# A change to a kernel

A Trainium2 kernel in Tile. Each change is traced through the code before it is run; then its result is given, and at the end why.

## The inputs

From the reference program:

~~~python
D_MODEL = 1024
BATCH = 1
SEQ = 256
DEPTH = 1
CHUNK = 64
D_MIX = 2 * D_MODEL
SSD_WIDTH = D_MIX // 2
SSD_HEAD_DIM = 64
SSD_HEADS = SSD_WIDTH // SSD_HEAD_DIM
SSD_GROUPS = 2
SSD_HPG = SSD_HEADS // SSD_GROUPS
SSD_STATE = 128
SSD_CONV = 4
SSD_CONV_CH = SSD_WIDTH + 2 * SSD_GROUPS * SSD_STATE
SC_WIDTH = D_MIX - SSD_WIDTH
SC_GROUP_DIM = 64
SC_GROUPS = SC_WIDTH // SC_GROUP_DIM
SC_CONV = 3
IN_COLS = SSD_WIDTH + SSD_CONV_CH + SSD_HEADS + 3 * SC_WIDTH
N_EXPERT_GROUPS = 4
EXPERTS_PER_GROUP = 8
N_EXPERTS = N_EXPERT_GROUPS * EXPERTS_PER_GROUP
TOP_K_IN_GROUP = 2
D_FF_EXPERT = D_MODEL // 2
EXPERT_BLOCK = 128
EPS = 1e-6
D_MIX_2 = D_MODEL
D_LRU = D_MIX_2 // 2
LRU_BLOCKS = 8
LRU_BLOCK = D_LRU // LRU_BLOCKS
CONV_WIDTH = 4
LRU_C = 8.0
GLA_HEADS = 4
GLA_DV = (D_MIX_2 - D_LRU) // GLA_HEADS
GLA_DK = GLA_DV // 2
GLA_K = GLA_HEADS * GLA_DK
GLA_V = GLA_HEADS * GLA_DV
GATE_RANK = 16
GATE_TAU = 16.0
D_FF = ((8 * D_MODEL // 3 + 255) // 256) * 256
def setup_inputs(seed=0):
    out = dict(first_inputs(seed))
    for name, value in second_inputs(seed + 1).items():
        if name != "x":
            out[name + "_2"] = value
    return out
def setup_inputs(seed=0):
    import zlib
    import numpy as np
    out = dict(_drawn_inputs(seed))
    spreads = {}
    factors = {'norm1_2': 2.931,
     'lru_ba_2': 42.729,
     'lru_bi_2': 33.63,
     'gla_b_alpha_2': 8.0,
     'gla_norm_2': 6.733,
     'norm2_2': 4.272,
     'final_norm_2': 7.755,
     'conv_b_2': 4.27}
    for name, (base, spread) in spreads.items():
        noise = np.random.default_rng([zlib.crc32(name.encode()), seed]).standard_normal(out[name].shape)
        drawn = base * np.exp(spread * noise) if base else spread * noise
        out[name] = __import__('jax').numpy.asarray(drawn.astype(out[name].dtype))
    for name, factor in factors.items():
        out[name] = (out[name] * factor).astype(out[name].dtype)
    return out
~~~

## The kernel

This version passes the check below. Parts that the changes do not touch are left out, as marked.

~~~python
from collections import deque
from contextlib import ExitStack
import concourse.bass as bass
import concourse.tile as tile
from concourse import mybir
from concourse._compat import with_exitstack
F32 = mybir.dt.float32
F32R = mybir.dt.float32r
I32 = mybir.dt.int32
BF16 = mybir.dt.bfloat16
AF = mybir.ActivationFunctionType
ALU = mybir.AluOpType
AX = mybir.AxisListType
PSUM = bass.MemoryType.PSUM
D = 1024
T = 256
NE = 32
CAP = 32
EPS = 1e-6
# ... lines 20 to 27 stand in the diff
EPOOL = ()
HTT = (250, 250, 251, 256)
NF = 22
MAGIC = float(0x5F3759DF)
LOG1P = (1.0, -0.4999990165233612, 0.3332996368408203, -0.24954134225845337, 0.1967593878507614,
# ... lines 33 to 43 left out
def kernel_body(ctx: ExitStack, tc: tile.TileContext, *aps, dbg=None, stage=9):
    nc = tc.nc
    A = dict(zip(_INS, aps))
    out = aps[len(_INS)]
    V, S, P, G = nc.vector, nc.scalar, nc.tensor, nc.gpsimd
    def dump(name, t):
        if dbg and name in dbg:
            nc.sync.dma_start(dbg[name], t)
    const = ctx.enter_context(tc.tile_pool(name="const", bufs=1, reuse_waits="tile"))
    ring = ctx.enter_context(tc.tile_pool(name="ring", bufs=RING))
# ... lines 54 to 60 stand in the diff
    h = big.tile([128, 2, D], F32, name="h")
    nc.sync.dma_start(h[:, 0, :], x_in[:, 0, :])
    nc.scalar.dma_start(h[:, 1, :], x_in[:, 1, :])
    iot = work.tile([128, 128], I32, name="iot")
    G.iota(iot, pattern=[[1, 128]], base=0, channel_multiplier=-1)
    ident = const.tile([128, 128], F32, name="ident")
    V.tensor_scalar(ident, iot, 0.0, None, op0=ALU.is_equal)
    identb = const.tile([128, 128], BF16, name="identb")
    V.tensor_scalar(identb, iot, 0.0, None, op0=ALU.is_equal)
    after = const.tile([128, 128], BF16, name="after")
    V.tensor_scalar(after, iot, 0.0, -1.0e30, op0=ALU.is_lt, op1=ALU.mult)
# ... lines 72 to 74 left out
    V.tensor_scalar(strict, iot, 0.0, None, op0=ALU.is_gt)
# ... lines 76 to 117 left out
            return ring.tile(shape, F32, name="raw", tag="raw")
# ... lines 119 to 147 left out
    G.iota(wfirst, pattern=[[-1, NE]], base=NE, channel_multiplier=0, allow_small_or_imprecise_dtypes=True)
    slots = const.tile([128, 128], F32, name="slots")
    G.iota(slots, pattern=[[1, 128]], base=-FAR, channel_multiplier=0, allow_small_or_imprecise_dtypes=True)
# ... lines 151 to 156 left out
    wa2 = const.tile([128, 4, 64], F32, name="wa2")
    wi2 = const.tile([128, 4, 64], F32, name="wi2")
# ... lines 159 to 182 left out
    def rsqrt_of(v, y, tmp, steps=3):
        V.tensor_scalar(tmp.bitcast(I32), v.bitcast(I32), 1, None, op0=ALU.logical_shift_right)
# ... lines 185 to 189 left out
    HALF = [(a, n, slice(n * 512, (n + 1) * 512)) for a in range(2) for n in range(2)]
    def rstd_chain(v, y, t):
        V.tensor_scalar(t.bitcast(I32), v.bitcast(I32), 1, None, op0=ALU.logical_shift_right)
# ... lines 193 to 199 left out
    def to_channels(src, tiles, hi, lo, quarters=((0, 0), (0, 1), (1, 0), (1, 1))):
# ... lines 201 to 211 left out
    def across_mm(dg, dst, p):
        P.matmul(p, ones, dg.rearrange("p a b -> p (a b)"), start=True, stop=True)
        S.activation(dst, p, AF.Copy)
# ... lines 215 to 218 left out
    def row_products(po, i, n, act, w, held, hold, order, done=None):
# ... lines 220 to 222 left out
        for a, j in order:
            ts, ns = slice(a * 128, (a + 1) * 128), slice(j * 512, (j + 1) * 512)
            for m, ((yh, yl), (wh, wl)) in enumerate(held):
                end = i == n - 1 and m == len(held) - 1
                P.matmul(po[a, j], yh[:, ts], wh[:, 0, ns], start=(i == 0), stop=False)
                P.matmul(po[a, j], yh[:, ts], wl[:, 0, ns], start=False, stop=False)
                P.matmul(po[a, j], yl[:, ts], wh[:, 0, ns], start=False, stop=end)
# ... lines 230 to 235 left out
        def tensor_tensor(self, *args, **kw):
            self.op = args, kw
# ... lines 238 to 240 left out
    def hilo(src, shape, bufs=4):
# ... lines 242 to 246 left out
        S.activation(hv, src, AF.Copy)
        lo_on[0].tensor_tensor(lv, src, hv.bitcast(F32), op=ALU.subtract)
        return hv, lv
    def stacked(dst, src, n):
        S.activation(dst[:n], src, AF.Copy)
        V.tensor_tensor(dst[32:32 + n], src, dst[:n].bitcast(F32), op=ALU.subtract)
# ... lines 253 to 257 left out
    cur = [0]
    def at(i, f, *args):
        due.setdefault(i, []).append((f, args))
    def later(n, f, *args):
        at(cur[0] + n, f, *args)
    pre = {}
    def at_pre(i, f, *args):
        pre.setdefault(i, []).append((f, args))
    def later_pre(n, f, *args):
        at_pre(cur[0] + n, f, *args)
    def run_units(units, ahead=2, ready=(), pool=lambda i: False):
        n = len(units)
        ready = list(ready)
        while len(ready) < min(ahead, n):
            ready.append(units[len(ready)][0]())
        prev = None
        for i in range(n):
            cur[0] = i
            lo_on[0] = G if pool(i + ahead) else V
            for f, args in pre.pop(i, []):
                f(*args)
            if len(ready) <= i + ahead < n:
                ready.append(units[i + ahead][0]())
            res = units[i][1](ready[i])
            ready[i] = None
            if prev:
                prev()
            for f, args in due.pop(i, []):
                f(*args)
            prev = (lambda f=units[i][2], r=res: f(r)) if units[i][2] else None
        lo_on[0] = V
        cur[0] = n
        if prev:
            prev()
        while due or pre:
            cur[0] = min([*due, *pre])
            for f, args in pre.pop(cur[0], []) + due.pop(cur[0], []):
                f(*args)
    def log1p_steps(u, acc):
        return [lambda: V.tensor_scalar(acc, u, LOG1P[-1], None, op0=ALU.mult)] + [
            lambda c=c: V.scalar_tensor_tensor(acc, acc, c, u, op0=ALU.add, op1=ALU.mult) for c in LOG1P[-2::-1]]
    def softplus_parts(x, dst, u):
        S.activation(u, x, AF.Abs)
        S.activation(u, u, AF.Exp, scale=-1.0)
        for f in log1p_steps(u, dst):
            f()
    def conv_taps(dst, o, w, n):
        S.activation(dst, o, AF.Copy, scale=w(n - 1))
# ... lines 306 to 308 left out
    wg, wu, wd = A["w_gate"][0], A["w_up"][0], A["w_down"][0]
    EW, EP = {}, {}
    eloads = deque([(0, "g"), (0, "u")])
    for e in range(1, NE):
# ... lines 313 to 318 stand in the diff
        src = (wg if m == "g" else wu)[e].rearrange("(k p) c -> p k c", p=128)
        for t, k0, n in parts:
            nc.sync.dma_start(t, src[:, k0:k0 + n, :])
            for i in range(0, n, 2):
                EP[e, (0 if m == "g" else 4) + (k0 + i) // 2] = t[:, i:i + 2, :]
    def load_expert():
        if eloads:
            e, m = eloads.popleft()
# ... lines 327 to 332 stand in the diff
                more_raw(None, 0)
        elif not (skip and skip.pop()):
            load_next2()
    wo2, wfi, wfo = A["w_out_2"][0], A["w_ffn_in_2"][0], A["w_ffn_out_2"][0]
    skip = [1, 1, 0, 0]
    R2 = {}
    loads2 = deque([("kq", 1024), ("lx", 0), ("v", 1536), ("lg", 512), ("g", 2048), (("wo", 0), 0), (("wo", 1), 0)])
    for c in range(11):
        loads2.append((("fi", c), 0))
# ... lines 342 to 344 left out
    def load_next2():
        if loads2:
            nm, c0 = loads2.popleft()
            if nm[0] == "wo":
                R2[nm] = raw_rows(wo2, 4 * nm[1])
            elif nm[0] == "fo":
                R2[nm] = raw_rows(wfo, 4 * nm[1], min(4, NF - 4 * nm[1]))
            elif nm[0] == "fi":
                t = R2[nm] = raw_tile([128, 8, 2, 256])
# ... lines 354 to 356 left out
            elif nm == "kq":
                t = R2[nm] = raw_tile([128, 8, 512])
                for c in (256, 0):
                    nc.sync.dma_start(t[:, :, c:c + 256], wcols("w_in_2", c0 + c, 256))
            else:
                R2[nm] = raw_cols("w_in_2", c0)
    def piece_split(e, j):
        src = EP[e, j] if (e, j) in EP else EW[e, "g" if j < 4 else "u"][:, 2 * (j % 4):2 * (j % 4) + 2, :]
        return hilo(src, (2, 512))
# ... lines 366 to 372 left out
    pend = deque([("bc", 2048), ("xs0", 1024), ("xs1", 1536),
                  ("c0", 3600), ("v0", 4624), ("b0", 2576), ("c1", 4112), ("v1", 5136), ("b1", 3088),
                  ("z0", 0), ("z1", 512), (2, None), (3, None), (0, None), (1, None)])
# ... lines 376 to 383 left out
    with ExitStack() as pp:
        psp = pp.enter_context(tc.tile_pool(name="psA0", bufs=1, space=PSUM, reuse_waits="tile"))
# ... lines 386 to 388 left out
        S.activation(small.tile([128, 1], F32, name="one"), ones[:, 0:1], AF.Sqrt)
        sq4, v, y = [small.tile([128, 2, 2], F32, name="sq4")] + [small.tile([128, 2], F32, name=n) for n in "vy"]
        for a, n, ns in HALF:
            if n:
                V.scalar_tensor_tensor(xn[:, a, ns], h[:, a, ns], 1.0, h[:, a, ns], op0=ALU.mult, op1=ALU.mult,
                                       accum_out=sq4[:, a, n:n + 1])
            else:
                S.activation(xn[:, a, ns], h[:, a, ns], AF.Square, accum_out=sq4[:, a, n:n + 1])
        V.tensor_tensor(v, sq4[:, :, 0], sq4[:, :, 1], op=ALU.add)
        V.tensor_scalar(v, v, 1.0 / D, EPS, op0=ALU.mult, op1=ALU.add)
        t = small.tile([128, 2], F32, name="t")
# ... lines 400 to 402 left out
        V.tensor_tensor(t, y, y, op=ALU.mult)
        V.tensor_tensor(t, t, v, op=ALU.mult)
        V.scalar_tensor_tensor(y, t, 1.5, y, op0=ALU.add, op1=ALU.mult)
        for a, n, ns in HALF:
            V.scalar_tensor_tensor(xn[:, a, ns], h[:, a, ns], y[:, a:a + 1], gmix[:, ns], op0=ALU.mult, op1=ALU.mult)
        keep_warm(psp, 9)
        early = []
        for i, q in enumerate(A_MAJOR):
            to_channels([xn[:, a, :] for a in range(2)],
                        lambda a, n: psp.tile([128, 4, 128], F32, name="tp", tag="tp", bufs=4), hnh, hnl, [q])
            if i in (0, 3):
                lo_on[0] = V if i else G
                early.append(hilo(R["bc"][:, :, len(early) * 128:len(early) * 128 + 128], (8, 128)))
    ps = psum_a.enter_context(tc.tile_pool(name="psA", bufs=1, space=PSUM, reuse_waits="tile"))
    sums = ps.tile([64, T], F32, name="sums")
    def col_unit(src, c0, after, m=128, tag="mm"):
        def sp():
            return hilo(src()[:, :, c0:c0 + m], (8, m))
        def mm(w):
            o = ps.tile([128, T], F32, name="mm", tag=tag, bufs={"mm": 3, "op": 2, "pp": 2}.get(tag, 1))
            for k in range(8):
                mm3(o[:m], w[0][:, k, :], w[1][:, k, :], hnh[:, k, :], hnl[:, k, :], k == 0, k == 7)
            return o
        return sp, mm, after
# ... lines 427 to 432 left out
    def narrow_unit(src, after, tag="mm"):
        def mm(w):
            o = ps.tile([128, T], F32, name="mm", tag=tag, bufs=3 if tag == "mm" else 1)
# ... lines 436 to 493 left out
    def after_xbc(dst, t):
        def f(o):
            acc = work.tile([128, T], F32, name="cacc", bufs=2)
# ... lines 497 to 624 left out
    def src(nm):
        return lambda: R[nm]
    gains = []
    units = [col_unit(src("bc"), t * 128, after_xbc(bc[:, t, :], 8 + t)) for t in range(4)]
# ... lines 629 to 657 left out
    def split_rows(m, g):
# ... lines 659 to 665 left out
        js = slice(4 * g, 4 * g + 4)
        src = (xs, sc)[m][:, js, :]
        S.activation(yhi[m][:, js, :], src, AF.Copy)
        V.tensor_tensor(ylo[m, g], src, yhi[m][:, js, :].bitcast(F32), op=ALU.subtract)
    held = []
    def add_rows(a, n):
        ns = slice(n * 512, (n + 1) * 512)
        V.tensor_tensor(h[:, a, ns], h[:, a, ns], po[a, n], op=ALU.add)
# ... lines 674 to 678 left out
    def route(a, n=None):
# ... lines 680 to 687 left out
        pt = ps.tile([128, 4, 128], F32, name="tp", tag=("mm", "tp", "mm", "yp")[2 * a + n], bufs=(3, 1, 3, 1)[2 * a + n])
# ... lines 689 to 693 left out
        else:
            S.activation(d, pt, AF.Copy)
    def row_unit(k, i):
        def sp():
            return hilo(R[k // 4][:, k % 4:k % 4 + 1, :], (1, D))
        def mm(w):
            if i == 0:
                for a, n, tag, bufs in ((0, 0, "acb", 2), (0, 1, "acb", 2), (1, 0, "yp", 1), (1, 1, "mm", 3)):
# ... lines 702 to 706 left out
        return sp, mm, None
    korder = list(range(8, 16)) + list(range(8))
    units += [row_unit(k, i) for i, k in enumerate(korder)]
    at(46, lambda: load_parts(*odd[0], [(work.tile([128, 4, 512], F32, name="rawx", tag="sc"), 0, 4)]))
    at(53, lambda: load_parts(*odd[0], [(work.tile([128, 2, 512], F32, name="rawx", tag="scc"), 4, 2),
                                        (big.tile([128, 2, 512], F32, name="rawx", tag="gain", bufs=2), 6, 2)]))
    first, early = early, []
    for j in range(2):
        at(len(units) - 3 + j, lambda j=j: early.append(piece_split(0, j)))
    at(48, lambda: S.activation(small.tile([128, 1], F32, name="one"), ones[:, 0:1], AF.Sqrt))
    run_units(units, ready=first)
    ss = small.tile([128, 2], F32, name="ss")
    L = [ROUTED[a] for a in range(2)]
    keep_warm(ps, WARM, "tp")
    pa.close()
    dump("h1", h)
# ... lines 723 to 725 left out
    def block2_consts():
        lam = cols2[:, c_lam:c_lam + 4]
        t1_, t2_ = [small.tile([128, 4], F32, name=f"lam{i}") for i in range(2)]
# ... lines 729 to 732 left out
        gains.append(gain_rows("final_norm", nc.gpsimd))
        V.tensor_tensor(gc, cols2[:, c_fn:c_fn + 8], cols2[:, c_n1:c_n1 + 8], op=ALU.mult)
    moe = ExitStack()
    mo = moe.enter_context(tc.tile_pool(name="mo", bufs=1, reuse_waits="tile"))
# ... lines 737 to 742 left out
    mx = mx_stack.enter_context(tc.tile_pool(name="mx", bufs=1, reuse_waits="tile"))
    mr_stack = ExitStack()
    more_raw(mr_stack.enter_context(tc.tile_pool(name="mr", bufs=1, reuse_waits="tile")), 2)
# ... lines 746 to 748 left out
    for a in range(2):
        G.tensor_tensor(xn[:, a, :], h[:, a, :], gains[0], op=ALU.mult)
    sq = mx.tile([128, D], F32, name="sq", tag="xse0")
    for a in range(2):
# ... lines 753 to 758 stand in the diff
    S.activation(small.tile([128, 1], F32, name="one"), ones[:, 0:1], AF.Exp)
    put_off = PutOff()
    lo_on[0] = put_off
    early.append(piece_split(0, 3))
    lo_on[0] = V
    def rstd():
        V.reciprocal(rs, t)
        G.tensor_tensor(t, rs, rs, op=ALU.mult)
        G.tensor_tensor(t, t, v, op=ALU.mult)
        G.tensor_scalar(t, t, -0.5, 1.5, op0=ALU.mult, op1=ALU.add)
        G.tensor_tensor(rs, rs, t, op=ALU.mult)
        for n in range(2):
            for a in range(2):
                x = xn[:, a, n * 512:(n + 1) * 512]
                S.activation(x, x, AF.Copy, scale=rs[:, a:a + 1])
# ... lines 774 to 817 left out
    V.tensor_tensor(d, m2, m1, op=ALU.subtract)
    for a in range(2):
        S.activation(ex[:, a, :], ex[:, a, :], AF.Exp, scale=rs[:, a:a + 1], accum_out=gw[:, a, :])
        S.activation(d[:, a, :], d[:, a, :], AF.Exp, scale=rs[:, a:a + 1])
    S.activation(small.tile([128, 1], F32, name="one"), ones[:, 0:1], AF.Silu)
# ... lines 823 to 828 left out
        V.tensor_scalar(g1, d, 1.0, None, op0=ALU.add)
        V.tensor_tensor(g1, g1, gw, op=ALU.mult)
        V.reciprocal(g1, g1)
        V.tensor_tensor(g2, g1, d, op=ALU.mult)
# ... lines 833 to 837 left out
    with ExitStack() as pp:
        OT, OG, CT = {}, {}, {}
        def slots_of(g):
            o = mx.tile([128, 2, 128], F32, name="oh", bufs=1)
# ... lines 842 to 845 left out
        def slots_back(g):
            o = mx.tile([128, 2, 128], F32, name="ohg", bufs=1)
# ... lines 848 to 851 left out
        def slots_turn(g):
# ... lines 853 to 855 left out
            c = mx.tile([128, 2, 128], F32R, name="ct")
            S.activation(c, p, AF.Copy)
# ... lines 858 to 860 left out
            gs = mx.tile([128, 1], F32, name="gs", bufs=2)
# ... lines 862 to 865 left out
        HS, SG = {}, {}
        def gather(g, hf):
            if g == 0:
                p = ps.tile([128, 4, 128], F32, name="gp", tag="mm", bufs=3)
# ... lines 870 to 876 left out
            ks = slice(4 * hf, 4 * hf + 4)
            if hf == 0:
                XS[g] = mx.tile([128, 8, 256], F32R, name="xse", tag=f"xse{g % 2}")
            xv = XS[g][:, ks, :].rearrange("p k (e q) -> p k e q", q=64)
            src = p.rearrange("p k (e c) -> p k e c", e=4)
            S.activation(xv[:, :, :, 0:32], src, AF.Copy)
            V.tensor_tensor(xv[:, :, :, 32:64], src, xv[:, :, :, 0:32].bitcast(F32), op=ALU.subtract)
        P1, PY = {}, {}
        def piece(e, j):
            x0 = 64 * (e % 4)
            def mm(w):
# ... lines 888 to 896 left out
            return (lambda: piece_split(e, j)), mm, None
        def evac(e, i):
            t = mx.tile([64, 512], F32, name=f"p1s{i}")
            S.activation(t, P1[e, i], AF.Copy)
            P1[e, i] = t
        def turn(e, i):
            if i == 0:
                HS[e] = ps.tile([128, 4, 64], F32, name="p2", tag="p2")
            p = HS[e]
            t = P1.pop((e, i))
            for f in range(4):
                P.matmul(p[:, f, 32 * i:32 * i + 32], t[:, f * 128:(f + 1) * 128], fold, start=True, stop=True)
            if i == 0:
# ... lines 910 to 916 stand in the diff
                PY[e // 4] = [ps.tile([128, 512], F32, name=f"py{n}") for n in range(2)]
            r = slice(32 * (e % 4), 32 * (e % 4) + 32)
            for n in range(2):
                P.matmul(PY[e // 4][n][r], HS[e][:, f, :], EW[e, "d"][:, f, n * 512:(n + 1) * 512],
# ... lines 921 to 924 left out
        def y_out(g):
# ... lines 926 to 929 left out
            for c in range(0, D, w):
                ns, y = slice(c, c + w), PY[g][c // 512][:, c % 512:c % 512 + w]
                S.activation(yh[:, ns], y, AF.Copy, scale=gs)
                V.scalar_tensor_tensor(yl[:, ns], y, gs, yh[:, ns].bitcast(F32), op0=ALU.mult, op1=ALU.subtract)
            ysb[g] = yh, yl
        def combine(g, a, n, tag=("pc", 2)):
            p = ps.tile([128, 512], F32, name="pc", tag=tag[0], bufs=tag[1])
            ns = slice(n * 512, (n + 1) * 512)
            for i in range(2):
                P.matmul(p, CT[g][0][:, a, :], ysb[g][i][:, ns], start=(i == 0), stop=(i == 1))
            V.tensor_tensor(h[:, a, ns], h[:, a, ns], p, op=ALU.add)
        def overflow():
            mr_stack.close()
            over = nc.values_load(cmax[0:1, 0:1], min_val=0, max_val=T)
            with tc.If(over > CAP), ExitStack() as ov:
                op_ = ov.enter_context(tc.tile_pool(name="ov", bufs=1))
                ow = ov.enter_context(tc.tile_pool(name="ow", bufs=2))
                def block(e, base):
# ... lines 948 to 957 left out
                    for hf in range(2):
# ... lines 959 to 964 left out
                        ks = slice(4 * hf, 4 * hf + 4)
# ... lines 966 to 977 left out
                    sg = op_.tile([128, 512], F32, name="osg")
                    S.activation(sg, pgu[0], AF.Silu)
                    V.tensor_tensor(sg, sg, pgu[1], op=ALU.mult)
                    p = ps.tile([128, 4, 128], F32, name="gp", tag="gp")
                    for f in range(4):
                        P.transpose(p[:, f, :], sg[:, f * 128:(f + 1) * 128], ident)
# ... lines 984 to 991 left out
                    for n in range(2):
                        ns = slice(n * 512, (n + 1) * 512)
                        wt = ow.tile([128, 4, 512], F32, name="owt")
                        nc.sync.dma_start(wt, wd[bass.ds(e, 1), :, ns].rearrange("o (k p) c -> p (o k) c", p=128))
# ... lines 996 to 998 left out
                        V.tensor_copy(y[:, ns], p)
                    for a in range(2):
                        for n in range(2):
                            ns = slice(n * 512, (n + 1) * 512)
                            p = ps.tile([128, 512], F32, name="oyp", tag="pc", bufs=2)
                            P.matmul(p, ct[:, a, :], y[:, ns], start=True, stop=True)
                            V.tensor_tensor(h[:, a, ns], h[:, a, ns], p, op=ALU.add)
# ... lines 1006 to 1011 left out
        X2, early2 = {}, []
        def pools2():
            hn = ctx.enter_context(tc.tile_pool(name="hn", bufs=1, side="right", reuse_waits="tile"))
            X2["pool"] = ExitStack()
            xc = X2["pool"].enter_context(tc.tile_pool(name="xc", bufs=1, side="right", reuse_waits="tile"))
            X2["hi"], X2["lo"] = [hn.tile([128, 8, T], F32R, name=f"hn{i}") for i in "hl"]
            X2["g"] = xc.tile([128, 2, D], F32, name="g2")
            X2["x"] = xc.tile([128, 512], F32, name="junk2")
            X2["sh"], X2["sg"] = [small.tile([128, 2, 2], F32, name=f"s{i}") for i in "hg"]
# ... lines 1021 to 1030 left out
        def last_turned(g):
            c = CT[g][0].rearrange("p a t -> p (a t)")
            hi, lo = X2["hi"], X2["lo"]
            for q in (0, 2):
# ... lines 1035 to 1040 left out
                for k in (2 * q, 2 * q + 2, 2 * q + 1, 2 * q + 3):
                    p = HT[k // 2][:, k % 2, :]
                    S.activation(hi[:, k, :], p, AF.Copy, scale=gc[:, k:k + 1])
                    V.scalar_tensor_tensor(lo[:, k, :], p, gc[:, k:k + 1], hi[:, k, :].bitcast(F32),
                                           op0=ALU.mult, op1=ALU.subtract)
# ... lines 1046 to 1057 stand in the diff
                early2.append(hilo(R2["kq"][:, :, c:c + 128], (8, 128)) if early2 else narrow(wz2))
        gather(0, 0)
        gather(0, 1)
        psum_a.close()
        ps = pp.enter_context(tc.tile_pool(name="psE", bufs=1, space=PSUM, reuse_waits="tile"))
# ... lines 1063 to 1073 left out
        for e in range(NE):
# ... lines 1075 to 1081 left out
            g = e // 4
            if e % 4 == 3:
                at(b + 8, y_out, g)
                if e == NE - 1:
# ... lines 1086 to 1093 stand in the diff
        at(249, overflow)
        at(250, pools2)
        for i, t in enumerate(HTT):
            at(t, h_turned, i)
        at(257, split2, 1)
        run_units([piece(e, j) for e in range(NE) for j in range(8)], ready=early, pool=lambda i: i in EPOOL)
    mx_stack.close()
    moe.close()
    dump("h2", h)
    if stage == 2:
        X2["pool"].close()
        return
    with ExitStack() as pc:
        hnh, hnl = X2["hi"], X2["lo"]
        gains += [gain_rows("norm2_2", nc.gpsimd), gain_rows("final_norm_2", nc.gpsimd)]
        mix = ExitStack()
        mw = mix.enter_context(tc.tile_pool(name="mw", bufs=1, reuse_waits="tile"))
        rsb = mw.tile([128, T], F32, name="rsb")
        v4, y4, t4 = [small.tile([128, 4], F32, name=f"w{i}") for i in range(3)]
        v1, v2, y1, y2, t2 = v4[:, 0:2], v4[:, 2:4], y4[:, 0:2], y4[:, 2:4], t4[:, 0:2]
        dg = mw.tile([128, 2, 128], F32, name="dg", tag="sq2", bufs=2)
        def scales2():
            V.tensor_tensor(v1, X2["sh"][:, :, 0], X2["sh"][:, :, 1], op=ALU.add)
            V.tensor_tensor(v2, X2["sg"][:, :, 0], X2["sg"][:, :, 1], op=ALU.add)
            V.tensor_scalar(v1, v1, 1.0 / D, EPS, op0=ALU.mult, op1=ALU.add)
            V.tensor_scalar(t2, v1, EPS, None, op0=ALU.mult)
# ... lines 1120 to 1148 stand in the diff
            nonlocal al, s2, vt
            X2["pool"].close()
            mw2 = mix.enter_context(tc.tile_pool(name="mw2", bufs=1, side="right", reuse_waits="tile"))
            al, s2, vt = [mw2.tile([128, 4, T], F32, name=n, tag=n) for n in ("al", "s2", "vt")]
            vt = vt.rearrange("p (a c) t -> p a (c t)", a=2)
            X2["mw2"] = mw2
        def after_lx(t):
            def f(o):
                def w(j):
                    return cols2[:, c_cw2 + 4 * j + t:c_cw2 + 4 * j + t + 1]
                a = xf[:, t, :]
                x = rg[:, t, :]
                V.tensor_tensor(x, o, rsb, op=ALU.mult)
                def first():
                    S.activation(a, x, AF.Identity, scale=w(3), bias=cols2[:, c_cb2 + t:c_cb2 + t + 1])
                def rest():
                    for j in (2, 1, 0):
                        s = 3 - j
                        V.scalar_tensor_tensor(a[:, s:], x[:, :T - s], w(j), a[:, s:], op0=ALU.mult, op1=ALU.add)
                later(1, first)
                later(1, rest)
                later_pre(2, gate_mm, t)
                if t == 3:
                    load_next2()
            return f
        def gate_mm(t):
            p = ps.tile([128, 2, T], F32, name="tp", tag="tq")
            for i in range(2):
                P.matmul(p[:, i, :], wab[i][:, t, :], xf[:, t, :], start=True, stop=True)
            later(0, gate_act, t, p)
        def gate_act(t, p):
            for i, (dst, c) in enumerate(((rg, c_ba), (ix, c_bi))):
                S.activation(dst[:, t, :], p[:, i, :], AF.Sigmoid, bias=cols2[:, c + t:c + t + 1])
            G.tensor_tensor(ix[:, t, :], ix[:, t, :], xf[:, t, :], op=ALU.mult)
        def lru_exp(t):
            S.activation(al[:, t, :], rg[:, t, :], AF.Exp, scale=sp8[:, 4 + t:5 + t])
            S.activation(rg[:, t, :], rg[:, t, :], AF.Tanh, scale=sp8[:, t:t + 1])
            if t == 3:
                G.tensor_tensor(s2, al, al, op=ALU.mult)
        def lru_q():
            V.scalar_tensor_tensor(s2, s2, 1.0, rg, op0=ALU.add, op1=ALU.mult)
        def lru_u():
            S.activation(s2, s2, AF.Sqrt)
            G.tensor_tensor(s2, s2, ix, op=ALU.mult)
# ... lines 1193 to 1195 left out
        def after_lg(t):
            def f(o):
                nonlocal gl
                if t == 0:
                    gl = X2["mw2"].tile([128, 4, T], F32, name="gl", tag="gl")
                V.tensor_tensor(gl[:, t, :], o, rsb, op=ALU.mult)
# ... lines 1202 to 1206 left out
        def lru_out(t):
            if t == 0:
                act["lh"], act["ll"] = [X2["mw2"].tile([128, 4, T], F32R, name="l" + n, tag=n) for n in ("al", "s2")]
            V.tensor_tensor(gl[:, t, :], gl[:, t, :], rg[:, t, :], op=ALU.mult)
            S.activation(act["lh"][:, t, :], gl[:, t, :], AF.Copy)
        def lru_lo(t):
            V.tensor_tensor(act["ll"][:, t, :], gl[:, t, :], act["lh"][:, t, :].bitcast(F32), op=ALU.subtract)
        zs = mw.tile([16, T], F32, name="zs", tag="zs")
        zb, zu, za, kd, qs, qd = [mw.tile([128, 2, T], F32, name=n, tag=n) for n in ("zb", "zu", "za", "kd", "qs", "qd")]
        eb = mw.tile([128, 2, 4], F32, name="eb")
# ... lines 1217 to 1225 stand in the diff
            for j in range(2):
                P.matmul(p[:, j, :], wal[:, j * 128:(j + 1) * 128], zs, start=True, stop=True)
            later(0, zexp)
        def zexp():
            for j in range(2):
                V.tensor_scalar(zb[:, j, :], Z["p"][:, j, :], cols2[:, c_gb + j:c_gb + j + 1], None, op0=ALU.add)
            S.activation(zu, zb, AF.Abs)
            S.activation(zu, zu, AF.Exp, scale=-1.0)
            poly = log1p_steps(zu, za)
            def steps(n):
# ... lines 1236 to 1245 stand in the diff
                V.tensor_tensor_scan(zu[:, j, :], cmask, zb[:, j, :], 0.0, op0=ALU.mult, op1=ALU.add)
            bv = zu.rearrange(c4, c=4)
            be = bv[:, :, :, 63:64]
            V.tensor_tensor(za.rearrange(c4, c=4), be.to_broadcast([128, 2, 4, 64]), bv, op=ALU.subtract)
            later(2, lambda: [S.activation(za, za, AF.Exp, scale=1.0 / 16),
                              S.activation(eb.unsqueeze(3), be, AF.Exp, scale=1.0 / 16)])
            later(2, kq_decay)
        def kq_decay():
            V.tensor_tensor(kd, kd, za, op=ALU.mult)
            V.tensor_tensor(qd.rearrange(c4, c=4), qs.rearrange(c4, c=4),
                            eb.unsqueeze(3).to_broadcast([128, 2, 4, 64]), op=ALU.mult)
        def after_k(j):
            return lambda o: V.tensor_tensor(kd[:, j, :], o, rsb, op=ALU.mult)
        def after_q(j):
            def f(o):
                V.scalar_tensor_tensor(qs[:, j, :], o, 0.125, rsb, op0=ALU.mult, op1=ALU.mult)
                if j == 1:
                    load_next2()
            return f
        def k_turn():
# ... lines 1266 to 1270 left out
            later(0, V.tensor_copy, Z["kdt"], p)
        def v_unit(i):
            def sp():
                return hilo(R2["v"][:, 2 * i:2 * i + 2, :], (2, 512))
            def mm(w):
                if i == 0:
                    Z["v"] = [ps.tile([128, 512], F32, name="op", tag="op", bufs=2) for _ in range(2)]
                for a in range(2):
                    ts = slice(a * 128, (a + 1) * 128)
# ... lines 1280 to 1284 left out
            def af(_):
                for a in range(2):
                    S.activation(vt[:, a, :], Z["v"][a], AF.Copy, scale=y2[:, a:a + 1])
                load_next2()
            return sp, mm, af if i == 3 else None
        st = [None] + [mw.tile([128, 2, 128], F32, name=f"st{c}") for c in range(1, 4)]
        sT = {}
        def update(c):
            r = slice((c % 2) * 64, (c % 2) * 64 + 64)
# ... lines 1294 to 1305 left out
            later(0, fin)
        def scores(a):
            sT[a] = mw.tile([128, 4, 128], F32, name="sT", tag=("zu", "za")[a])
            ts = slice(a * 128, (a + 1) * 128)
            for s in range(2):
                p = ps.tile([128, 2, 128], F32, name="sc", tag=("tq", "ss")[s])
                r = slice(s * 64, s * 64 + 64)
                for j in range(2):
                    P.matmul(p[:, j, :], kd[r, j, ts], qs[r, j, ts], start=True, stop=True)
                later(0, lambda p=p, s=s: V.tensor_tensor(sT[a][:, s::2, :], p,
                                                          diag[:, None, :].to_broadcast([128, 2, 128]), op=ALU.mult))
        def after_g(hd):
            def f(o):
                if hd % 2 == 0:
                    Z["sg", hd // 2] = mw.tile([128, 2, T], F32, name="sg", tag=("wab0", "wab1")[hd // 2])
                V.tensor_tensor(Z["sg", hd // 2][:, hd % 2, :], o, rsb, op=ALU.mult)
# ... lines 1322 to 1324 left out
        def g_silu():
            for i in range(2):
                S.activation(Z["sg", i], Z["sg", i], AF.Silu)
        def og_gate():
            for i in range(2):
                o = Z["og", i]
                G.tensor_tensor(o, o, Z["sg", i], op=ALU.mult)
        def attend(hd):
# ... lines 1333 to 1344 left out
            def evac():
                S.activation(sq, p, AF.Square)
# ... lines 1347 to 1351 left out
            later(0, evac)
            later_pre(1, sums_)
        n3 = [mw.tile([128, 2, 4], F32, name=f"n{i}") for i in range(3)]
        def gla_norm0():
            Z["nv"] = mw.tile([4, T], F32, name="nv", tag="zs")
            S.activation(Z["nv"], Z["ss"], AF.Copy, scale=1.0 / 128)
            Z["nr"] = mw.tile([64, T], F32R, name="nr", tag="cmask")
            G.memset(Z["nr"].bitcast(F32), 0.0)
        def gla_norm1():
# ... lines 1361 to 1367 left out
            G.tensor_scalar(v, v, -0.5, None, op0=ALU.mult)
            for _ in range(3):
                G.tensor_tensor(t, y, y, op=ALU.mult)
                G.tensor_tensor(t, t, v, op=ALU.mult)
                G.tensor_scalar(t, t, 1.5, None, op0=ALU.add)
                G.tensor_tensor(y, y, t, op=ALU.mult)
# ... lines 1374 to 1383 left out
        def gla_split(i):
# ... lines 1385 to 1389 left out
            lo = mw.tile([128, 2, T], F32R, name="gl_", tag=("zu", "za")[i])
            S.activation(hi, o, AF.Copy)
# ... lines 1392 to 1394 left out
        def rows_mm(k, n_k, act_, w, tags, hold, order, done):
            if k == 0:
                for i, (a, n, _) in enumerate(HALF):
                    po[a, n] = ps.tile([128, 512], F32, name="po", tag=tags[i], bufs=3 if tags[i] == "mm" else 2)
            row_products(po, k, n_k, act_, w, held, hold, order, done)
        TURN3 = {(0, 1): [(0, 0)], (1, 1): [(1, 0), (0, 1), (1, 1)]}
        def mixed(a, n):
            ns = slice(n * 512, (n + 1) * 512)
            if not x3:
                x3.extend(X2["mw2"].tile([128, D], F32, name="x3", tag=t) for t in ("gl", "vt"))
            V.tensor_tensor(h[:, a, ns], h[:, a, ns], po[a, n], op=ALU.add)
            (V if a else G).tensor_tensor(x3[a][:, ns], h[:, a, ns], gains[2][:, ns], op=ALU.mult)
            for b in TURN3.get((a, n), ()):
                to_channels(x3, lambda a, n: ps.tile([128, 4, 128], F32, name="tp", tag=("tp", "tq", "ss", "mm")[2 * a + n],
                                                     bufs=(1, 1, 1, 3)[2 * a + n]), hnh, hnl, [b])
        x3 = []
        def row_unit2(k):
            def mm(w):
# ... lines 1413 to 1416 left out
                rows_mm(k, 8, (hi, lo), w, ("op", "op", "mm", "mm"), 2, N_MAJOR, mixed)
                if k % 4 == 3:
                    load_next2()
            return (lambda: hilo(R2["wo", k // 4][:, k % 4:k % 4 + 1, :], (1, D))), mm, None
        def src2(nm):
            return lambda: R2[nm]
        def from_scale(f):
# ... lines 1424 to 1437 stand in the diff
        for hd in range(4):
            at_pre(17 + hd // 2, attend, hd)
        at(19, gla_norm0)
        at_pre(20, gla_norm1)
        at_pre(22, gla_norm2)
        at(21, g_silu)
        at(22, og_gate)
        for i in range(2):
            at_pre(23 + i, gla_scale, i)
# ... lines 1447 to 1449 left out
        at(16, lru_q)
        at(17, lru_u)
        for t in range(4):
            at(18 + t // 2, lru_scan, t)
# ... lines 1454 to 1468 stand in the diff
        late = pc.enter_context(tc.tile_pool(name="late", bufs=1, reuse_waits="tile"))
        xn = late.tile([128, 2, D], F32, name="xn3")
        rsb = late.tile([128, T], F32, name="rsb3")
        dg = late.tile([128, 2, 128], F32, name="dg3")
        junk = late.tile([128, 512], F32, name="junk")
        def squares():
            for a, n, ns in HALF:
                S.activation(junk, h[:, a, ns], AF.Square, accum_out=X2["sh"][:, a, n:n + 1])
        def mean_rstd():
            V.tensor_tensor(v1, X2["sh"][:, :, 0], X2["sh"][:, :, 1], op=ALU.add)
            V.tensor_scalar(v1, v1, 1.0 / D, EPS, op0=ALU.mult, op1=ALU.add)
            rstd_chain(v1, y1, t2)
        squares()
        with ExitStack() as pp:
            ps = pp.enter_context(tc.tile_pool(name="psF", bufs=1, space=PSUM, reuse_waits="tile"))
            sgf, actf = {}, {}
            def gate_unit(f):
                def after(o):
                    t = sgf[f] = late.tile([128, T], F32, name="sgf", bufs=3)
                    V.tensor_tensor(t, o, rsb, op=ALU.mult)
                    def silu():
                        S.activation(t, t, AF.Silu)
                        G.tensor_tensor(t, t, rsb, op=ALU.mult)
                    (later(1, silu) if f else silu())
                return col_unit(lambda: R2["fi", f // 2][:, :, 0, :], (f % 2) * 128, after if f > 1 else lambda o: at(SCALE, after, o),
                                tag="pp" if f == 2 else "mm")
            def up_unit(f):
                def after(o):
                    at(max(cur[0] + 1, SCALE + 1 + f), gated, o)
                    if f % 2 == 1:
                        load_next2()
                def gated(o):
                    t = sgf.pop(f)
                    V.tensor_tensor(t, t, o, op=ALU.mult)
                    later(1, act_split, f, t)
                return col_unit(lambda: R2["fi", f // 2][:, :, 1, :], (f % 2) * 128, after, tag="pp" if f == 1 else "mm")
            def act_split(f, t):
                hi = late.tile([128, T], F32R, name="ah", bufs=5)
                lo = late.tile([128, T], F32R, name="al", bufs=5)
                S.activation(hi, t, AF.Copy)
# ... lines 1509 to 1511 left out
            fs = [[small.tile([128, 1], F32, name=f"f{a}{i}") for i in range(4)] for a in range(2)]
            def final(a, n):
                ns = slice(n * 512, (n + 1) * 512)
                x, (s0, s1, v, y) = xn[:, a, :], fs[a]
                V.tensor_tensor(h[:, a, ns], h[:, a, ns], po[a, n], op=ALU.add)
                S.activation(junk, h[:, a, ns], AF.Square, accum_out=(s0, s1)[n])
                (V if a and n else G).tensor_tensor(x[:, ns], h[:, a, ns], gains[3][:, ns], op=ALU.mult)
                if n:
# ... lines 1520 to 1523 left out
                    S.activation(x[:, 0:512], x[:, 0:512], AF.Copy, scale=y)
# ... lines 1525 to 1527 left out
            def out_unit(f):
                def mm(w):
# ... lines 1530 to 1532 left out
                return (lambda: hilo(R2["fo", f // 4][:, f % 4:f % 4 + 1, :], (1, D))), mm, None
            units = []
            for f in range(NF):
                units += [gate_unit(f), up_unit(f)]
                if f >= 3:
                    units.append(out_unit(f - 3))
            units += [out_unit(NF - 3), out_unit(NF - 2), out_unit(NF - 1)]
            at(1, lambda: [mean_rstd(), across(y1, dg)])
            at_pre(SCALE, lambda: across_mm(dg, rsb, ps.tile([128, T], F32, name="rsp", tag="rsp")))
            run_units(units, ready=early3, pool=lambda i: i in (3, 4))
_INS = ['x', 'norm_mix', 'w_in', 'ssd_conv_w', 'ssd_conv_b', 'dt_bias', 'a_log', 'd_skip', 'ssd_norm',
        'sc_conv_w', 'sc_norm', 'w_out', 'norm_ffn', 'w_router_group', 'w_router_expert', 'w_gate', 'w_up',
        'w_down', 'final_norm', 'norm1_2', 'w_in_2', 'conv_w_2', 'conv_b_2', 'lru_wa_2', 'lru_ba_2',
        'lru_wi_2', 'lru_bi_2', 'lru_lambda_2', 'gla_w_alpha_2', 'gla_b_alpha_2', 'gla_norm_2', 'w_out_2',
        'norm2_2', 'w_ffn_in_2', 'w_ffn_out_2', 'final_norm_2']
_OUTS = [((1, 256, 1024), 'float32')]
def kernel(**inputs):
# ... lines 1550 to 1556 left out
    for name in _INS:
        a = _np.ascontiguousarray(inputs[name])
        arrays[f"in_{name}_dram"] = a
        args.append(nc.dram_tensor(f"in_{name}_dram", a.shape, _mybir.dt.from_np(a.dtype), kind="ExternalInput").ap())
    for i, (shape, dtype) in enumerate(_OUTS):
        dt = _mybir.dt.from_np(_np.dtype(dtype))
        args.append(nc.dram_tensor(f"out_{i}_dram", shape, dt, kind="ExternalOutput").ap())
# ... lines 1564 to 1567 left out
~~~

## The check

Each version is built for the chip and then run in the instruction-level simulator with its race detector on. The run must end, and the outputs must be finite and agree with the reference within bounds. A version can fail by a data race, a semaphore race, a deadlock, NaN or inf, wrong values, a read of memory that it has not written, or a refusal by the build. The simulator fills memory that was never written with NaN and refuses most reads of bytes that still belong to an earlier tile. Tile gives a tile its slot at its first write; tiles of one tag take their slots in the order in which the code first writes them, while other ready work may be reordered; a deadlock over slots is found when the kernel is built. The race detector takes semaphore waits and drains, with what follows from them, as order. Queue order serves between TensorE's matmuls and transposes, except in the row-tile case below; on another engine it does not order a compute instruction's write after an earlier compute instruction's read, whatever the distance. It also counts as data races, when nothing orders them, two engines on one PSUM bank and 32-partition quadrant, reads included; two matmuls from different row tiles of one tiling mode into one bank and quadrant; and two Pool instructions in which different Q7 cores both read or both write the same 16 partitions, the cores being counted from each operand's start partition. A wait on an engine's compute instruction covers its earlier compute instructions. Most reads of SBUF or PSUM bytes last written under another tensor's name are refused, padding included.

## Change 1, to the kernel above

~~~diff
--- before.py
+++ after.py
@@ -20,8 +20,12 @@
 RING = 5
 FAR = 1000
 RSTD = 5
-WARM = 20
+WARM = 17
+STEPS = (5, 5)
+P2 = (4, 5, 6, 7, 8, 9, 10, 11, 12)
+KT = 13
 LATE = 1
+PART = 6
 LEAD = 5
 DOWN0 = (3, 4, 5, 6)
 WARM2 = 4
@@ -54,7 +58,7 @@
     split = ctx.enter_context(tc.tile_pool(name="split", bufs=1, reuse_waits="tile"))
     big = ctx.enter_context(tc.tile_pool(name="big", bufs=1, reuse_waits="tile"))
     ctx.enter_context(tc.manual_schedule())
-    small = ctx.enter_context(tc.tile_pool(name="small", bufs=2))
+    small = ctx.enter_context(tc.tile_pool(name="small", bufs=1))
     pa = ctx.enter_context(ExitStack())
     work = pa.enter_context(tc.tile_pool(name="pa", bufs=1, reuse_waits="tile"))
     x_in = A["x"].rearrange("o (a p) d -> p (o a) d", p=128)
@@ -313,6 +317,7 @@
         eloads += [(e, "g"), (e, "u"), (e - 1, "d")] if e <= LATE else [(e, "g"), (e - 1, "d"), (e, "u")]
     eloads.append((NE - 1, "d"))
     odd = [(0, "g"), (2, "u")]
+    part = (PART, "g")
     for t in odd:
         eloads.remove(t)
     def load_parts(e, m, parts):
@@ -327,6 +332,9 @@
             t = EW[e, m] = raw_tile([128, 4, D] if m == "d" else [128, 8, 512])
             src = {"g": wg, "u": wu, "d": wd}[m][e].rearrange("(k p) c -> p k c", p=128)
             n = (4 if m == "d" else 8) // (4 if e == NE - 1 else 1)
+            if (e, m) == part:
+                nc.sync.dma_start(t[:, 2:, :], src[:, 2:, :])
+                return
             for k in range(0, t.shape[1], n):
                 nc.sync.dma_start(t[:, k:k + n, :], src[:, k:k + n, :])
             if not eloads:
@@ -753,6 +761,7 @@
         S.activation(sq, h[:, a, :], AF.Square, accum_out=ss[:, a:a + 1])
     load_parts(*odd[1], [(mx.tile([128, 4, 512], F32, name="rawx", tag="xse1"), 0, 4)] +
                [(big.tile([128, 2, 512], F32, name="rawx", tag="gain", bufs=2), k, 2) for k in (4, 6)])
+    load_parts(*part, [(mx.tile([128, 2, 512], F32, name="rawq"), 0, 2)])
     v, rs, t = [small.tile([128, 2], F32, name=n) for n in "vyt"]
     G.tensor_scalar(v, ss, 1.0 / D, EPS, op0=ALU.mult, op1=ALU.add)
     S.activation(t, v, AF.Sqrt)
@@ -910,7 +919,7 @@
                 SG[e] = mx.tile([128, 4, 32], F32, name="sg", bufs=1)
                 S.activation(SG[e], p[:, :, 0:32], AF.Silu)
             else:
-                HS[e] = mx.tile([128, 4, 32], F32, name="hs", bufs=2)
+                HS[e] = mx.tile([128, 4, 32], F32, name="hs", bufs=1)
                 V.tensor_tensor(HS[e], SG.pop(e), p[:, :, 32:64], op=ALU.mult)
         def down(e, f):
             if e % 4 == 0 and f == 0:
@@ -1046,12 +1055,11 @@
         def last_rows(g):
             for (a, n, ns), tag in zip(HALF, (("p2", 1), ("py0", 1), ("py1", 1), ("gp", 1))):
                 combine(g, a, n, tag)
+                if not a:
+                    G.tensor_tensor(X2["g"][:, a, ns], h[:, a, ns], gains[1][:, ns], op=ALU.mult)
+            split2(1)
             for a, n, ns in HALF:
-                (V if a else G).tensor_tensor(X2["g"][:, a, ns], h[:, a, ns], gains[1][:, ns], op=ALU.mult)
-        def squares2():
-            for src, acc in ((h, X2["sh"]), (X2["g"], X2["sg"])):
-                for a, n, ns in HALF:
-                    S.activation(X2["x"], src[:, a, ns], AF.Square, accum_out=acc[:, a, n:n + 1])
+                S.activation(X2["x"], h[:, a, ns], AF.Square, accum_out=X2["sh"][:, a, n:n + 1])
         def split2(n):
             for _ in range(n):
                 c = 128 + 128 * len(early2)
@@ -1086,8 +1094,6 @@
                     at(b + 9, last_turned, g)
                     at(b + 9, split2, 1)
                     at(b + 9, last_rows, g)
-                    at(b + 9, split2, 1)
-                    at(b + 9, squares2)
                     continue
                 for a, n, _ in HALF:
                     at(b + 9 + a, combine, g, a, n)
@@ -1120,29 +1126,39 @@
             V.scalar_tensor_tensor(v2, v2, 1.0 / D, t2, op0=ALU.mult, op1=ALU.add)
             rsqrt_of(v4, y4, t4)
             across(y2, dg)
-        def rows2_():
-            for a in range(2):
-                S.activation(h[:, a, :], X2["g"][:, a, :], AF.Copy, scale=y1[:, a:a + 1])
-            dump("x2", h)
+        def rows2_(a):
+            S.activation(h[:, a, :], X2["g"][:, a, :], AF.Copy, scale=y1[:, a:a + 1])
+            if a:
+                dump("x2", h)
+                more_bufs()
+        def gains2():
+            for n in range(2):
+                ns = slice(n * 512, (n + 1) * 512)
+                V.tensor_tensor(X2["g"][:, 1, ns], h[:, 1, ns], gains[1][:, ns], op=ALU.mult)
+        def squares2():
+            for a, n, ns in HALF:
+                S.activation(X2["x"], X2["g"][:, a, ns], AF.Square, accum_out=X2["sg"][:, a, n:n + 1])
         psm = ExitStack()
         ps = psm.enter_context(tc.tile_pool(name="psC", bufs=1, space=PSUM, reuse_waits="tile"))
         def buf(name, tag=None, dt=F32):
             return mw.tile([128, 4, T], dt, name=name, tag=tag or name)
-        SCALE = 4
+        SCALE = 5
         wab = [mw.tile([128, 4, 128], F32, name=f"wab{i}", tag=f"wab{i}") for i in range(2)]
         diag = mw.tile([128, 128], F32, name="diag")
         cmask = mw.tile([128, T], F32, name="cmask")
-        def masks():
-            for t, src_ in zip(wab, (wa2, wi2)):
+        def blanks():
+            for t in wab:
                 G.memset(t, 0.0)
-                for s in range(2):
-                    r = slice(s * 64, (s + 1) * 64)
-                    G.tensor_copy(t[r, :, r], src_[r])
             G.memset(diag, 0.0)
             for s in range(2):
                 G.memset(diag[s * 64:(s + 1) * 64, s * 64:(s + 1) * 64], 1.0)
             G.memset(cmask, 1.0)
             G.memset(cmask.rearrange("p (c t) -> p c t", c=4)[:, :, 0:1], 0.0)
+        def blocks():
+            for t, src_ in zip(wab, (wa2, wi2)):
+                for s in range(2):
+                    r = slice(s * 64, (s + 1) * 64)
+                    V.tensor_copy(t[r, :, r], src_[r])
         xf, rg, ix = [buf(n) for n in ("xf", "rg", "ix")]
         al = s2 = gl = vt = None
         def more_bufs():
@@ -1217,9 +1233,10 @@
         c4 = "p j (c t) -> p j c t"
         Z = {}
         def after_z(o):
-            S.activation(zs, o[32:48], AF.Copy)
-            V.tensor_tensor(zs, zs, o[:16], op=ALU.add)
-            V.tensor_tensor(zs, zs, rsb[:16], op=ALU.mult)
+            z1 = za[:16, 0, :]
+            V.tensor_tensor(z1, o[32:48], rsb[32:48], op=ALU.mult)
+            V.tensor_tensor(zs, o[:16], rsb[:16], op=ALU.mult)
+            V.tensor_tensor(zs, zs, z1, op=ALU.add)
             later_pre(1, zf)
         def zf():
             Z["p"] = p = ps.tile([128, 2, T], F32, name="tp", tag="tp")
@@ -1236,10 +1253,10 @@
                 for _ in range(n):
                     poly.pop(0)()
                 if poly:
-                    later(1, steps, 2)
+                    later(1, steps, STEPS[1])
                 else:
                     later(1, la)
-            later(1, steps, 4)
+            later(1, steps, STEPS[0])
         def la():
             V.scalar_tensor_tensor(zb, zb, 0.0, za, op0=ALU.min, op1=ALU.subtract)
             for j in range(2):
@@ -1424,14 +1441,15 @@
             return lambda o: at(SCALE, f, o)
         units = [narrow_unit(lambda: wz2, from_scale(after_z), tag="ss")]
         units += [col_unit(src2("kq"), 256 + j * 128, from_scale(after_k(j))) for j in range(2)]
-        units += [col_unit(src2("kq"), j * 128, after_q(j), tag=("mm", "op")[j]) for j in range(2)]
-        units += [col_unit(src2("lx"), t * 128, after_lx(t)) for t in range(4)]
+        units += [col_unit(src2("kq"), j * 128, (after_q(j), from_scale(after_q(j)))[j < SCALE - 4], tag=("mm", "op")[j])
+                  for j in range(2)]
+        units += [col_unit(src2("lx"), t * 128, after_lx(t), tag="mm" if t else "op") for t in range(4)]
         units += [v_unit(i) for i in range(4)]
         units += [col_unit(src2("lg"), t * 128, after_lg(t)) for t in range(4)]
         units += [col_unit(src2("g"), t * 128, after_g(t)) for t in range(4)]
         units += [row_unit2(i) for i in range(8)]
-        at_pre(13, k_turn)
-        at_pre(13, scores, 0)
+        at_pre(KT, k_turn)
+        at_pre(KT, scores, 0)
         at_pre(14, scores, 1)
         for c in range(3):
             at_pre(14 + c, update, c)
@@ -1454,15 +1472,18 @@
             at(19 + t // 2, lru_out, t)
             at(20 + t // 2, lru_lo, t)
         at(18, lru_gelu)
-        at(1, scales2)
+        at(0, blanks)
+        at(0, gains2)
+        at(2, squares2)
+        at(2, scales2)
         at_pre(SCALE, lambda: across_mm(dg, rsb, ps.tile([128, T], F32, name="rsp", tag="tq")))
-        at(SCALE, rows2_)
-        at(5, more_bufs)
-        at(3, masks)
+        at(6, blocks)
+        for a in range(2):
+            at(6 + a, rows2_, a)
         early3 = []
         for j in range(2):
             at(len(units) - 2 + j, lambda j=j: early3.append(hilo(R2["fi", 0][:, :, j, 0:128], (8, 128))))
-        run_units(units, ready=early2, pool=lambda i: i in (4, 6, 7, 8, 9, 10, 11, 12))
+        run_units(units, ready=early2, pool=lambda i: i in P2)
         psm.close()
         mix.close()
         dump("x3", h)
~~~

### Trace

1. Hunks in order.
 - Constants: WARM 20 to 17; STEPS, P2, KT, PART are new.
 - Pool `small`: bufs 2 to 1.
 - `part = (6, "g")`: `load_expert` fills only k 2..7 of that ring tile, and `load_parts` fills k 0..1 into a new mx tile `rawq` [128,2,512].
 - `hs`: bufs 2 to 1.
 - `last_rows`: Pool forms only the a=0 gain product; `split2` and the squares of h move inside.
 - Block 2: `gains2`, `squares2`, `rows2_(a)`, `blanks`/`blocks`; `more_bufs` is called from `rows2_(1)`; SCALE 4 to 5.
 - `after_z` moves to VectorE with scratch in `za`; `steps` runs 5 and 5.
 - `after_q(0)` is deferred; lx0 takes PSUM tag "op"; registrations change.

2. `small` with one slot. Printed repeats of a name are "one", "v", "y" and "t". "one" is written and never read. The first v/y/t end with `V.scalar_tensor_tensor(xn[:, a, ns], h..., y[:, a:a + 1]...)`, before the second set made by `for n in "vyt"`. The others (sq4, ss, lam0/1, sh/sg, w0..w2, f00..f13) are distinct names. Two live tiles of one name in an omitted line would deadlock, but those lines are not shown; no printed one does.

3. Expert 6, piece 0. `load_parts` sets EP[6, (0+0)//2] = EP[6,0] = rawq[:, 0:2, :]. `piece_split(6,0)` therefore takes EP. Pieces 1, 2, 3 read EW[6,"g"] at k 2:4, 4:6, 6:8, all written by `t[:, 2:, :]`. Does anything read the unwritten k 0:2? Only j=0 would, and EP catches it. The early `return` skips `if not eloads`, but (31,"d") is last in the queue, so that branch is not lost. The up pieces use j 4..7 from "u", untouched.

4. Space: rawq adds 4096 B per partition; `hs` gives back 512 B and `small` at least 32 B per tag. The total cannot be formed from the printed lines.

5. The rawq DMA sits on the sync queue behind the `odd[1]` loads, two of which take tag "gain" slots. Could that close a cycle? Those slots wait on readers such as `piece_split(0, 3)`, which needs ACT and VectorE but not rawq. rawq's own tile has a fresh slot and is first read for unit 48. No cycle.

6. `hs` in one slot. `turn(e,1)` writes HS[e] and `down(e, 0..3)` reads it. The registrations of turn and down are left out. For e%4==3, `at(b + 8, y_out, g)` needs all downs done; turn(e+1,1) comes a whole expert (8 units) after turn(e,1), which cannot precede piece 8e+7. With b a fixed offset of 8e, downs ending by b+8 leave the next turn at or after that. On the printed lines the next write follows the last read.

7. `last_rows(7)`: the four combines write h; Pool reads h[:,0] and gains[1] and writes X2["g"][:,0]; `split2(1)` runs; the squares write X2["sh"] with junk X2["x"]. `split2` is defined later in the same scope but called during `run_units`. Call counts: one at b+9, one here, one at 257, giving early2 = z, kq 256, kq 384. That matches units 0, 1, 2.

8. X2["g"][:,1] and X2["sg"]: who writes them before `scales2`? At 0, `gains2` (VectorE, both halves); at 2, `squares2` and then `scales2`, in registration order. All eight `sh`/`sg` columns are written, and Tile adds the waits.

9. gains[1] is now read after `gains += [norm2_2, final_norm_2]` is traced. If `gain_rows` shares the two "gain" slots, is there a deadlock? gains[2] takes the free slot; gains[3]'s DMA, issued from Pool, would wait for `gains2`. `gains2` needs h, gains[1] and the X2["g"] tile: no Pool instruction after that DMA. VectorE has nothing before it at unit 0 that needs one either: early2 holds three ready units, and P2 starts at 4. The builder's treatment of a first write traced before the previous holder's last read is the remaining question. The code has one already: tag "gain" `rawx` tiles of `odd[1]` are traced before `piece_split(0, 3)` reads EP[0,3], itself in that tag. Since `gains2` is ready and VectorE has nothing before it that waits for that DMA, the slot comes free. `gain_rows` itself is not shown, so some risk stays.

10. PSUM with SCALE=5. Trips: i=0 z in ss; 1, 2, 3 are k0, k1, q0 in the three mm slots; 4 is q1 in op; 5 is lx0 in the second op. At i=5, `pre` runs `across_mm` into rsb (tag tq), then lx0's matmuls, then `prev()` evacuates q1, then due[5] evacuates z, k0, k1, q0. lx1 at i=6 needs an mm slot, freed by k0's evacuation. Does lx0 need a slot freed later? No: "op" has two. v_unit at 9 takes both op slots, freed at 5 and 6. The tags mm 3, op 2, tp, tq, ss add to eight banks.

11. rsb before use: `after_q(1)` runs in `prev()` at 5, after pre[5]. `from_scale` for q0 is called in `prev()` at i=4 and registers at(5), so it is popped in time. kd and qs are complete at 5.

12. `after_z`: `V.tensor_tensor(z1, o[32:48], rsb[32:48])` has one PSUM and one SBUF input, both at partition 32, with output at 0. The Trainium skill's VectorE page makes the hang condition two SBUF tensor inputs in different quadrants; here only one is SBUF. Its PSUM page allows one PSUM tensor input, which holds. The second and third instructions sit at partition 0. rsb covers 128 partitions. z1 is a view of `za`, so the name is the same, and `log1p_steps(zu, za)` overwrites za wholly with its first `tensor_scalar`.

13. `steps`: `poly.pop(0)` has no guard. len(poly) = len(LOG1P), whose tail is not printed. The passing code needs 4+2k terms; the new one needs a multiple of 5, so 10 fits and 8 would raise. The second coefficient is -0.4999990, 1e-6 from -1/2, and the fifth 0.19676, close to 1/5; a fit on [0,1] that tight needs about ten terms, more than eight. The count 10 is an inference, not a printed line.

14. Chain timing: after_z at 5, zf pre 6, zexp due 6, steps at 7 and 8, la at 9, exponentials and kq_decay at 11. `k_turn` and `scores(0)` at pre 13 come after. The tag "zu" reuse by scores follows la's last reads.

15. wab: Pool zeros it at 0, VectorE copies the blocks at 6, and `gate_mm(0)` reads it at pre 8 (lx0's `prev` at 6 plus 2). Cross-engine order comes from Tile's dependencies. The copies have one SBUF input each, at start 0 or 64, matching the output.

16. `more_bufs` at 7 closes xc after `rows2_(1)` read X2["g"]; no later read of X2["g"] or X2["x"] is printed. al, s2, vt are needed only after gate_act at 8 or v_unit's after at 13. h[:, a] is rewritten at 6 and 7, long before `mixed`, and after `gains2` read it.

17. Weighing: no printed fault. The riskiest new access is the late read of gains[1] against its slot's reuse, closed by `at(0, gains2)`, which waits for nothing on Pool's blocked queue. Residual risks are space, the LOG1P length and unseen `small` tiles, all of which would fall at build. The forecast is a pass.

Verdict before the run: it passes the check (chance of passing: 80 in 100).

### Result

The version deadlocked.

~~~text
DeadlockException: Deadlock detected!
Tile raw_8147 (needed by I-8148, InstDMACopy from kernel.py::364) is waiting for a slot of tag 'raw' (without tag= or offset=, a tile's tag is its name) of pool 'ring' (bufs=5); all of that tag's slots are held by raw_7467, raw_7539, raw_7644, raw_7837, raw_7969.
Tile sgf_7942 (needed by I-7943, InstTensorTensor from kernel.py::1509) is waiting for a slot of tag 'sgf' (without tag= or offset=, a tile's tag is its name) of pool 'late' (bufs=3); all of that tag's slots are held by sgf_7871, sgf_7873, sgf_7877.
If the tiles on a line above must be live at the same time, raise bufs= for their tag or give some of them another tag.
  line 1585, in kernel: with _tile.TileContext(nc) as tc:
~~~

## Trying a fix

The change raises the one variable `SCALE` from 4 to 5 for block 2, but `gate_unit`, `up_unit` and an `at_pre` of the last stage read it too. There, unit 5 writes three `sgf` tiles: gate 2's in `prev()`, then gates 0 and 1's from due[5], the message's sgf_7871, sgf_7873, sgf_7877. `gated(0)` now runs at 6 and `act_split(0)`, the tile's last reader, in due[7]. Gate 3's `prev()` at 7 comes earlier and needs sgf_7942, so its VectorE write likely blocks the split behind it. raw_8147 is likely a follow-on: its ring slots wait on later splits. With 4, `act_split(0)` falls at 6. The repair must restore that timing in the last stage only; a fourth buffer would spend space instead.

~~~diff
--- before.py
+++ after.py
@@ -1503,4 +1503,5 @@
         with ExitStack() as pp:
             ps = pp.enter_context(tc.tile_pool(name="psF", bufs=1, space=PSUM, reuse_waits="tile"))
+            SCALE = 4
             sgf, actf = {}, {}
             def gate_unit(f):
~~~

All three late uses of `SCALE` get back the value of the passing version, so the first `sgf` tile is split at 6, before gate 3 at 7. Block 2 keeps 5: its deferred lambdas have all run before the new assignment. No tile, bank or byte is added, and the order of ring loads is unchanged. What remains is a fault in block 2's new order that only the simulator would show. Chance of passing: 88 in 100.

The patched version passed the check.

The pass confirms that restoring 4 for the last stage removes the deadlock, and that block 2 runs with 5; the patched version was not run on a chip. The patch cures the fault for the check and gives up nothing of the change's block 2 schedule, only the later trips that it brought to the last stage. That VectorE holds the blocked split was a guess at left-out lines, marked as likely; that `act_split` is the tile's last reader rests on left-out lines too. A fourth `sgf` buffer is another place, untried.

## Why change 1 failed

A new tile of a tag needs a free slot at its first write, and a slot is freed only by the last use of the tile in it. The first half stands in the check's rules and the message states the wait; the order of the trips comes from `run_units`, where `prev()` runs before the callbacks due in the same trip. The last stage's lines stood in the original kernel too, protected only by the value that block 2 then gave to `SCALE`.

On a chip. The build stops while the instructions are being ordered, so no program exists and nothing reaches a chip.

The trace in hindsight. No step ran the trips of the last stage; step 2 only listed its `small` tiles. Step 1 recorded "SCALE 4 to 5", and steps 10 and 11 ran only the first block 2 units, as if the constant ended there. A search for the name finds `after if f > 1 else lambda o: at(SCALE, after, o)` in `gate_unit` and `at(max(cur[0] + 1, SCALE + 1 + f), gated, o)` in `up_unit`, and counting live tiles against `name="sgf", bufs=3` would have followed.

Step 17's "no printed fault" was therefore false. Step 9's conclusion on the "gain" slots held: the patched version keeps `gains2` where the change put it, and it passed. Step 13's concern about the polynomial's length did not come about: `STEPS` is unchanged in the patched version, which passed.

To carry over. When a change retunes a shared schedule constant, find every use of its name and rerun each pipeline that reads it, counting the live tiles of each tag against `bufs` at the trip where one more is requested, with `prev()` placed before the callbacks due in that trip.
